# A change to a kernel

A Trainium2 kernel in Tile for eight cores. Each change is traced through the code before it is run; then its result is given, and at the end why.

## The inputs

From the reference program:

~~~python
D_MODEL = 1024
BATCH = 1
SEQ = 1024
DEPTH = 1
N_META = 16
GRID_W = 64
EPS = 1e-6
MLA_HEADS = 8
MLA_NOPE = 128
MLA_ROPE = 64
MLA_V = 128
MLA_Q_RANK = 256
MLA_KV_RANK = 256
MLA_WIDTH = MLA_HEADS * MLA_V
ROPE_BASE = 10000.0
Q_BLOCK = 128
NA_HEADS = 16
NA_HEAD_DIM = 64
NA_WIDTH = NA_HEADS * NA_HEAD_DIM
NA_WIN_R = 8
NA_WIN_C = 16
D_INNER = MLA_WIDTH + NA_WIDTH
IN_SIZES = (MLA_Q_RANK, MLA_KV_RANK, MLA_ROPE, MLA_WIDTH, NA_WIDTH, NA_WIDTH, NA_WIDTH, NA_WIDTH)
D_IN_PROJ = sum(IN_SIZES)
kernel_name = "hybrid_mla_neighbourhood_attention_encoder_layer"
_drawn_inputs = setup_float32
def setup_float32(seed: int = 0) -> dict:
    key = jax.random.key(0)
    ks = jax.random.split(key, 20)
    f32 = jnp.float32
    def nrm(k, shape, scale):
        return jax.random.normal(k, shape, f32) * scale
    def gain(k, shape):
        return 1.0 + 0.05 * jax.random.normal(k, shape, f32)
    return {
        "x": jax.random.normal(ks[0], (BATCH, SEQ, D_MODEL), f32),
        "meta_tokens": nrm(ks[1], (N_META, D_MODEL), 1.0),
        "norm_w": gain(ks[2], (DEPTH, D_MODEL)),
        "w_in": nrm(ks[3], (DEPTH, D_MODEL, D_IN_PROJ), D_MODEL ** -0.5),
        "q_lat_norm_w": gain(ks[4], (DEPTH, MLA_Q_RANK)),
        "kv_lat_norm_w": gain(ks[5], (DEPTH, MLA_KV_RANK)),
        "w_uq": nrm(ks[6], (DEPTH, MLA_Q_RANK, MLA_HEADS * (MLA_NOPE + MLA_ROPE)), MLA_Q_RANK ** -0.5),
        "w_ukv": nrm(ks[7], (DEPTH, MLA_KV_RANK, MLA_HEADS * (MLA_NOPE + MLA_V)), MLA_KV_RANK ** -0.5),
        "mla_qn_w": gain(ks[8], (DEPTH, MLA_NOPE)),
        "mla_qpe_w": gain(ks[9], (DEPTH, MLA_ROPE)),
        "mla_kn_w": gain(ks[10], (DEPTH, MLA_NOPE)),
        "mla_kpe_w": gain(ks[11], (DEPTH, MLA_ROPE)),
        "na_q_norm_w": gain(ks[12], (DEPTH, NA_HEAD_DIM)),
        "na_k_norm_w": gain(ks[13], (DEPTH, NA_HEAD_DIM)),
        "na_rel_bias": nrm(ks[14], (DEPTH, NA_HEADS, 2 * NA_WIN_R - 1, 2 * NA_WIN_C - 1), 0.5),
        "na_meta_bias": nrm(ks[15], (DEPTH, NA_HEADS, N_META), 0.5),
        "w_out": nrm(ks[16], (DEPTH, D_INNER, D_MODEL), D_INNER ** -0.5),
    }
def setup_float32(seed=0):
    import zlib
    import numpy as np
    out = dict(_drawn_inputs(seed))
    spreads = {}
    factors = {'norm_w': 7.907,
     'q_lat_norm_w': 8.0,
     'kv_lat_norm_w': 8.0,
     'mla_qn_w': 8.0,
     'mla_qpe_w': 8.0,
     'mla_kn_w': 8.0,
     'mla_kpe_w': 8.0,
     'na_q_norm_w': 8.0,
     'na_k_norm_w': 8.0,
     'na_meta_bias': 5.907}
    for name, (base, spread) in spreads.items():
        noise = np.random.default_rng([zlib.crc32(name.encode()), seed]).standard_normal(out[name].shape)
        drawn = base * np.exp(spread * noise) if base else spread * noise
        out[name] = jnp.asarray(drawn.astype(out[name].dtype))
    for name, factor in factors.items():
        out[name] = (out[name] * factor).astype(out[name].dtype)
    return out
def setup_inputs():
    return {k: jnp.asarray(v).astype(jnp.bfloat16) for k, v in setup_float32(0).items()}
~~~

## The kernel

This version passes the check below. Parts that the changes do not touch are left out, as marked.

~~~python
import numpy as np
import ml_dtypes
import concourse.bass as bass
from concourse import mybir
from concourse import replica_groups as RG
from contextlib import ExitStack
ALU = mybir.AluOpType
AF = mybir.ActivationFunctionType
AX = mybir.AxisListType
BF = mybir.dt.bfloat16
FH = mybir.dt.float16
F32 = mybir.dt.float32
EPS = 1e-6
ALL = [list(range(8))]
# ... lines 15 to 29 left out
    ident = np.eye(128)
# ... lines 31 to 35 left out
    c0 = np.clip(c - 8, 0, 48)
# ... lines 37 to 47 left out
def kernel(tc, ins, outs):
# ... lines 49 to 60 left out
    with ExitStack() as st:
        cp = st.enter_context(tc.sbuf_pool(name="const", bufs=1))
        wk = st.enter_context(tc.sbuf_pool(name="work", bufs=3))
        sm = st.enter_context(tc.sbuf_pool(name="small", bufs=8))
# ... lines 65 to 69 left out
        def S(shape=(128, 512)):
            return sp_.tile(list(shape), F32, name="s")
        def O(shape):
            return op_.tile(list(shape), F32, name="o")
        def TP(dt):
            return tpp.tile([128, 8, 128], dt, name="tp")
# ... lines 76 to 78 left out
        E = mybir.EngineType
        manual = tc.manual_schedule(engines={E.PE, E.DVE, E.Activation, E.Pool, E.SP})
        manual.__enter__()
        x_own = T([128, 1024], BF, "x_own")
# ... lines 83 to 86 left out
        ident = const[:, 0:128]
        identh = const[:, 128:256].bitcast(FH)
# ... lines 89 to 117 left out
        rope_q = T([128, 8, 128], F32, "rope_q")
# ... lines 119 to 123 left out
        late1.append(sdma(out=rope_q[:], in_=rope_d[16:1040, :].rearrange("(t p) c -> p t c", p=128)))
        wo = T([128, 16, 1024], BF, "wo")
# ... lines 126 to 131 left out
        for i, nm_ in ((6, "na_q_norm_w"), (7, "na_k_norm_w")):
# ... lines 133 to 141 left out
        NP = 4
        PNI = [T([128, 640], BF, f"pni{i}") for i in range(NP)]
        PNE = [T([128, 640], BF, f"pne{i}") for i in range(NP)]
        PM = [T([128, 1152], BF, f"pm{i}") for i in range(2)]
        Vm = T([128, 9, 129], BF, "Vm")
        qpe = T([128, 8, 128], FH, "qpe")
        rrel = T([64, 2, 16], BF, "rrel")
        lw = T([128, 5], F32, "lw")
        kTz = T([128, 2, 1040], FH, "kTz")
        Vna = T([128, 8, 2, 65], BF, "Vna")
        Vx = T([128, 5, 2, 65], BF, "Vx")
        gT = [T([128, 1024], BF, f"gT{i}") for i in range(2)]
        th = T([128, 512], F32, "th")
        qkn = T([128, 9, 256], FH, "qkn")
        jkn = [T([128, 4, 65], F32, f"jkn{i}") for i in range(2)]
        jkm = [T([128, 3, 129], F32, f"jkm{i}") for i in range(2)]
# ... lines 158 to 179 left out
        def rsq(dst, src, n, p=128, eps=True):
            t_ = sm.tile([128, 4], F32, name="ln_t")
            nc.scalar.activation(t_[0:p, 0:n], src, AF.Ln, bias=epsT[0:p, :] if eps else 0.0)
            nc.scalar.activation(dst, t_[0:p, 0:n], AF.Exp, scale=-0.5)
        sndh = T([128, 8, 128], FH, "sndh")
        hT = T([128, 8, 8, 128], FH, "hT")
# ... lines 186 to 217 left out
        every = T([128, 8, 5, 128], FH, "every")
        msn = T([128, 5, 16], FH, "msn")
        with tc.collective(replica_groups=ALL, shared_outs=[hT[:], every[:]], sems=2) as cc:
            inc = cc.remote_dma_broadcast_einops(hT[:], sndh[:], remote_sem=cc.sems[0], repeat="R p a f -> S p R a f")
            cc.wait_inc(cc.sems[0], inc, acquire=[hT[:]])
# ... lines 223 to 233 left out
            def rope_w(dst, tab, w, n, eng=nc.vector):
                p = tab.shape[0]
                eng.tensor_tensor(dst[:, :, 0:64], tab[:, :, 0:64], w.unsqueeze(1).to_broadcast([p, n, 64]), op=ALU.mult)
                eng.tensor_tensor(dst[:, :, 64:96], tab[:, :, 64:96],
                                        w[:, 32:64].unsqueeze(1).to_broadcast([p, n, 32]), op=ALU.mult)
                eng.tensor_tensor(dst[:, :, 96:128], tab[:, :, 96:128],
                                        w[:, 0:32].unsqueeze(1).to_broadcast([p, n, 32]), op=ALU.mult)
            def rope_apply(dst, src, tab, p, n, eng=nc.vector):
                t1 = cp.tile([128, n, 64], F32, name=f"rope1_{n}", tag=f"rope1_{n}")
                t2 = cp.tile([128, n, 64], F32, name=f"rope2_{n}", tag=f"rope2_{n}")
                eng.tensor_tensor(t1[0:p], src, tab[:, :, 0:64], op=ALU.mult)
                eng.tensor_tensor(t2[0:p, :, 0:32], src[:, :, 32:64], tab[:, :, 64:96], op=ALU.mult)
                eng.tensor_tensor(t2[0:p, :, 32:64], src[:, :, 0:32], tab[:, :, 96:128], op=ALU.mult)
                eng.tensor_tensor(dst, t1[0:p], t2[0:p], op=ALU.add)
# ... lines 248 to 250 left out
            def lat_mm(lhs, p, with_q):
                pb = S()
                pk = O([128, 64])
                c0 = 0 if with_q else 256
# ... lines 255 to 258 left out
            def lat_stats(pb, pk, p, with_q):
                ms = T([128, 3], F32, f"lat_ms{p}")
                tot = T([128, 3], F32, f"lat_tot{p}")
                jk = wk.tile([128, 256], F32, name="jk256")
                i0 = 0 if with_q else 1
                for i, (src, n) in enumerate([(pb[0:p, 0:256], 256), (pb[0:p, 256:512], 256), (pk[0:p], 64)]):
                    if i >= i0:
                        sq = nc.scalar.activation(jk[0:p, 0:n], src, AF.Square, scale=n ** -0.5, accum_out=ms[0:p, i:i + 1])
                rsq(tot[0:p, i0:3], ms[0:p, i0:3], 3 - i0, p)
                return tot, sq
            def lat_norm(pb, pk, tot, p, ropetab, with_q):
                ln = T([128, 640], FH, f"lat_n{p}")
                nc.vector.memset(ln[0:p, 576:640], 0.0)
                nc.scalar.activation(ln[0:p, 256:512], pb[0:p, 256:512], AF.Copy, scale=tot[0:p, 1:2])
                kp = T([128, 1, 64], F32, f"kp{p}")
                nc.vector.tensor_scalar(kp[0:p, 0, :], pk[0:p], tot[0:p, 2:3], None, ALU.mult)
                if with_q:
                    nc.vector.tensor_scalar(ln[0:p, 0:256], pb[0:p, 0:256], tot[0:p, 0:1], None, ALU.mult)
                rope_apply(ln[0:p, 512:576].unsqueeze(1), kp[0:p], ropetab, p, 1)
                return ln
            def lat_tr(ln, p, dst, with_q):
                tp = TP(FH)
                b0 = 0 if with_q else 2
                for i in range(b0, 5):
                    nc.tensor.transpose(tp[:, i, 0:p], ln[0:p, i * 128:(i + 1) * 128], identh[0:p, 0:p])
                return nc.vector.tensor_tensor(dst[:, b0:5, :], tp[:, b0:5, 0:p],
                                               lw[:, b0:5].unsqueeze(2).to_broadcast([128, 5 - b0, p]), op=ALU.mult)
            X = T([128, 32, 64], BF, "X")
            def toep_mm(q):
                pb = S([128, 16, 32])
                for kc in range(16):
                    o = 63 - (q * 16 + kc)
                    nc.tensor.matmul(pb[:, kc, :], lhsT=anti[:, o:o + 128], rhs=rrel[:].rearrange("p a b -> p (a b)"), start=True, stop=True)
                return pb
            def toep_ev(q, pb):
                nc.vector.tensor_tensor(X[:, :, q * 16:(q + 1) * 16].rearrange("p a k -> p k a"), pb[:],
                                        mask[:, q * 16:(q + 1) * 16].unsqueeze(2).to_broadcast([128, 16, 32]), op=ALU.add)
            pb, pk = lat_mm(sndh, 128, True)
            late_memsets()
            hm_ = h_norm(xm[:], 16, ssqm)
            tpb = [toep_mm(0), toep_mm(1)]
            tot, sq = lat_stats(pb, pk, 128, True)
            for d in late0:
                after(sq, d)
            toep_ev(0, tpb[0])
            ln = lat_norm(pb, pk, tot, 128, rope_own[:], True)
            toep_ev(1, tpb[1])
            h_transpose(hm_, 16, hm)
            ev = lat_tr(ln, 128, snd, True)
            for d in late1:
                after(ev, d)
            inc = cc.remote_dma_broadcast_einops(every[:], snd[:], remote_sem=cc.sems[1], repeat="R p a f -> S p R a f")
            cc.wait_inc(cc.sems[1], inc, acquire=[every[:]])
        tpb = [toep_mm(2), toep_mm(3)]
        toep_ev(2, tpb[0])
        toep_ev(3, tpb[1])
        pb, pk = lat_mm(hm, 16, False)
        tot, sq = lat_stats(pb, pk, 16, False)
        ln = lat_norm(pb, pk, tot, 16, rmw[:], False)
        lat_tr(ln, 16, msn, False)
        Xf = X[:].rearrange("p (h i) k -> p h (i k)", h=2)
        XI = T([128, 2, 592], BF, "XI")
        for hh in range(2):
            nc.gpsimd.tensor_copy(XI[:, hh, 0:576], Xf[:, hh, 3 * 64:12 * 64])
            nc.gpsimd.tensor_copy(XI[:, hh, 576:592], mb[:, hh, :])
            nc.gpsimd.memset(XI[0:64, hh, 512:576], -30000.0)
            nc.gpsimd.memset(XI[64:128, hh, 0:64], -30000.0)
        qT = T([128, 1024], FH, "qT")
        qnT = T([128, 1024], FH, "qnT")
        qpT = T([128, 1024], FH, "qpT")
        knT = T([128, 1040], FH, "knT")
        mq = T([128, 9, 2, 128], FH, "mq")
        qpr = T([128, 8, 64], F32, "qpr")
        yT = [sndh[:].bitcast(BF), h_[:].bitcast(BF).rearrange("p (a b) -> p a b", b=128)]
        yr = [T([128, 8, 128], BF, f"yr{i}") for i in range(2)]
        smx = T([128, 8, 16], F32, "smx")
# ... lines 335 to 371 stand in the diff
            def cp(self):
# ... lines 373 to 388 stand in the diff
                                        self.pb[0:p, 0:256].rearrange("p (a b) -> p a b", b=64),
                                        self.r[0:p].unsqueeze(2).to_broadcast([p, 4, 64]), op=ALU.mult)
# ... lines 391 to 408 stand in the diff
                    return
# ... lines 410 to 428 stand in the diff
                self.pb = pb = S([128, 448])
                if t < 8:
                    for b in range(2):
                        nc.tensor.matmul(pb[:, 0:192], lhsT=src[:, b, :], rhs=wuq[:, b, :], start=b == 0, stop=b == 1)
                for b in range(2):
                    mm = nc.tensor.matmul(pb[0:p, 192:448], lhsT=src[:, 2 + b, 0:p], rhs=wukv[:, b, :], start=b == 0, stop=b == 1)
                if t == 0:
                    for d in late2:
                        after(mm, d)
# ... lines 438 to 444 stand in the diff
                else:
                    nc.scalar.activation(jk[0:p, 1, 0:128], pb[0:p, 192:320], AF.Square)
            def red(self):
                p, jk = self.p, self.jk
                self.ms = ms = sm.tile([128, 4], F32, name="ms4")
                if self.t < 8:
                    nc.vector.tensor_reduce(ms[:, 0:3], jk[:], AX.X, ALU.add)
                else:
# ... lines 453 to 681 stand in the diff
~~~

## The check

Each version is built for the chip and then run in the instruction-level simulator with its race detector on. The run must end, and the outputs must be finite and agree with the reference within bounds. A version can fail by a data race, a semaphore race, a deadlock, NaN or inf, wrong values, a read of memory that it has not written, or a refusal by the build. The simulator fills memory that was never written with NaN and refuses most reads of bytes that still belong to an earlier tile. Tile gives a tile its slot at its first write; tiles of one tag take their slots in the order in which the code first writes them, while other ready work may be reordered; a deadlock over slots is found when the kernel is built.

## Change 1, to the kernel above

~~~diff
--- before.py
+++ after.py
@@ -335,37 +335,101 @@
         nmx = T([128, 8], F32, "nmx")
         vmeta = T([16, 2, 64], BF, "vmeta")
         EDGE = {0: 7, 1: 5, 6: 3, 7: 1}
-        cnt = {"i": 0, "e": 0, "m": 0}
+        cnt = {"i": 0, "e": 0, "m": 0, "jkn": 0, "jkm": 0}
         flat = lambda ap: ap.rearrange("p a b -> p (a b)")
+        OPS = {}
+        CAP = dict(s=4, tp=2, op=2, sb=3, ptn=3, ptm=3, y=3, pi=4, pe=4, pm=2, jkn=2, jkm=2, th=1)
+        class Op:
+            def __init__(self, name, eng, dur, fn, deps, alloc, use):
+                self.name, self.eng, self.dur, self.fn = name, eng, dur, fn
+                self.deps = [d if isinstance(d, tuple) else (d, None) for d in deps]
+                self.alloc, self.use = alloc, use
+                OPS[name] = self
         class Unit:
-            def a(self): pass
-            def b0(self): pass
-            def b1(self): pass
-            def c(self): pass
-            def dp(self): pass
-            def dn(self): pass
-            def sq(self): pass
-            def red(self): pass
-            def cp(self): pass
-            def le(self): pass
-            def dq(self): pass
-            def ta(self): pass
-            def tc_(self): pass
-            def dv(self): pass
-            def e(self): pass
-            def f(self): pass
+            def op(self, key, eng, dur, deps=(), alloc=(), use=(), fn=None):
+                nm = self.nm_
+                own = lambda h: nm + "/" + h
+                deps = [(d if isinstance(d, tuple) else d if "." in d else nm + "." + d) for d in deps]
+                Op(nm + "." + key, eng, dur, fn or getattr(self, key), deps,
+                   [(a.split(":")[0], own(a.split(":")[1])) for a in alloc],
+                   [own(u) for u in use] + [own(a.split(":")[1]) for a in alloc])
+        def schedule(ops, start):
+            prio = {o.name: i for i, o in enumerate(ops)}
+            uses = {}
+            for o in ops:
+                for h in o.use:
+                    uses[h] = uses.get(h, 0) + 1
+            freed, log = {}, {p: [] for p in CAP}
+            fin, begin = {}, {}
+            queues = {e: [o for o in ops if o.eng == e] for e in "PAVG"}
+            free = {e: start for e in "PAVG"}
+            now, left = start, len(ops)
+            while left:
+                nxt = []
+                for e in "PAVG":
+                    if free[e] > now + 1e-9:
+                        nxt.append(free[e])
+                        continue
+                    for o in queues[e]:
+                        t = 0.0
+                        for d, lat in o.deps:
+                            if d not in fin:
+                                t = None
+                                break
+                            if lat is None:
+                                lat = 0.03 if OPS[d].eng == e == "P" else 0.15
+                            t = max(t, fin[d] + lat)
+                        if t is None:
+                            continue
+                        for i, (p, h) in enumerate(o.alloc):
+                            k = len(log[p]) - CAP[p] + sum(x[0] == p for x in o.alloc[:i])
+                            if k >= 0:
+                                if uses[log[p][k]]:
+                                    t = None
+                                    break
+                                t = max(t, freed[log[p][k]] + 0.15)
+                        if t is None:
+                            continue
+                        if t > now + 1e-9:
+                            nxt.append(t)
+                            continue
+                        begin[o.name], fin[o.name] = now, now + o.dur
+                        free[e] = now + o.dur
+                        nxt.append(free[e])
+                        for p, h in o.alloc:
+                            log[p].append(h)
+                        for h in o.use:
+                            uses[h] -= 1
+                            freed[h] = max(freed.get(h, 0), fin[o.name])
+                        queues[e].remove(o)
+                        left -= 1
+                        break
+                assert nxt, [(e, [o.name for o in queues[e]][:4]) for e in "PAVG"]
+                now = min(nxt)
+            return sorted(ops, key=lambda o: (begin[o.name], prio[o.name])), begin, fin
         class InQKV(Unit):
             def __init__(self, t):
                 self.t, self.p = t, (128 if t < 8 else 16)
+                self.nm_ = f"I{t}"
+                self.op("a", "P", 1.62, alloc=["s:pb"])
+                self.op("sq", "A", 0.264, ["a"], ["jkn:jk"], ["pb"])
+                self.op("cp", "A", 0.158, ["a"], use=["pb"])
+                self.op("red", "V", 0.34, ["sq"], use=["jk"])
+                self.op("ln", "A", 0.1, ["red"])
+                self.op("ex", "A", 0.1, ["ln"])
+                self.op("dn", "V", 0.335, ["ex"], use=["pb"])
+                if t >= 4:
+                    self.op("vx", "G", 0.92 if t == 8 else 0.23, ["cp"])
             def a(self):
                 self.pb = S()
                 for k in range(8):
                     l = hT[:, self.t, k, :] if self.t < 8 else hm[:, k, :]
                     nc.tensor.matmul(self.pb[0:self.p, 0:384], lhsT=l, rhs=wn[:, k, 0:384], start=k == 0, stop=k == 7)
             def sq(self):
-                t, p, pb = self.t, self.p, self.pb
-                jk = self.jk = jkn[t % 2]
-                nc.scalar.activation(jk[0:p, :, 0:64], pb[0:p, 0:256].rearrange("p (a b) -> p a b", b=64), AF.Square)
+                p = self.p
+                self.jk = jkn[cnt["jkn"] % 2]
+                cnt["jkn"] += 1
+                nc.scalar.activation(self.jk[0:p, :, 0:64], self.pb[0:p, 0:256].rearrange("p (a b) -> p a b", b=64), AF.Square)
             def red(self):
                 self.ms = sm.tile([128, 4], F32, name="ms4")
                 nc.vector.tensor_reduce(self.ms[0:self.p], self.jk[0:self.p], AX.X, ALU.add)
@@ -373,16 +437,22 @@
                 t = self.t
                 v = self.pb[0:self.p, 256:384].rearrange("p (h d) -> p h d", h=2)
                 nc.scalar.copy(Vna[:, t, :, 0:64] if t < 8 else vmeta[:], v)
+            def vx(self):
+                t = self.t
                 if t == 8:
                     for i in range(4):
                         nc.gpsimd.tensor_copy(Vx[64:80, i, :, 0:64], vmeta[:])
                     nc.gpsimd.tensor_copy(Vx[0:16, 4, :, 0:64], vmeta[:])
-                elif t >= 4:
+                else:
                     nc.gpsimd.tensor_copy(Vx[0:64, t - 4, :, :], Vna[0:64, t, :, :])
-            def le(self):
+            def ln(self):
+                p = self.p
+                self.lt = sm.tile([128, 4], F32, name="ln_t")
+                nc.scalar.activation(self.lt[0:p], self.ms[0:p], AF.Ln)
+            def ex(self):
                 p = self.p
                 self.r = sm.tile([128, 4], F32, name="r4")
-                rsq(self.r[0:p], self.ms[0:p], 4, p, eps=False)
+                nc.scalar.activation(self.r[0:p], self.lt[0:p], AF.Exp, scale=-0.5)
             def dn(self):
                 t, p = self.t, self.p
                 nc.vector.tensor_tensor(qkn[0:p, t, :].rearrange("p (a b) -> p a b", b=64),
@@ -391,18 +461,28 @@
         class InG(Unit):
             def __init__(self, half, q):
                 self.half, self.q = half, q
+                self.nm_ = f"G{half}{q}"
+                self.op("a", "P", 2.15, GDEP, ["s:pg"])
+                self.op("th_", "A", 0.5 + (1.3 if half == 0 and q == 0 else 0), ["a"] + LNS, ["th:th"], ["pg"])
+                self.op("g", "V", 0.6, ["th_"], use=["pg", "th"])
             def a(self):
                 self.pg = S()
                 c0 = 512 - self.half * 128
                 for k in range(8):
                     nc.tensor.matmul(self.pg[:], lhsT=wn[:, k, c0:c0 + 128], rhs=hT[:, self.q * 4:self.q * 4 + 4, k, :], start=k == 0, stop=k == 7)
-            def c(self):
+            def th_(self):
                 nc.scalar.activation(th[:], self.pg[:], AF.Tanh, scale=0.5)
+            def g(self):
                 nc.vector.scalar_tensor_tensor(gT[self.half][:, self.q * 512:self.q * 512 + 512], th[:], 1.0, self.pg[:], ALU.add, ALU.mult)
         class QKT(Unit):
             def __init__(self, t, n):
                 self.t, self.n = t, n
-            def ta(self):
+                self.nm_ = f"Q{t}"
+                self.op("a", "P", 0.075 * n * (1 if t == 8 else 2), [f"I{t + i}.dn" for i in range(n)], ["tp:tp"])
+                if t < 8:
+                    self.op("q", "A", 0.145 + 0.107 * n, ["a"], use=["tp"])
+                self.op("k", "V", 0.13 + 0.134 * n, ["a"], use=["tp"])
+            def a(self):
                 self.tp = TP(FH)
                 if self.t == 8:
                     nc.tensor.transpose(self.tp[:, 0, 0:16], qkn[0:16, 8, 128:256], identh[0:16, 0:16])
@@ -410,19 +490,31 @@
                 for j in range(2):
                     for i in range(self.n):
                         nc.tensor.transpose(self.tp[:, j * 4 + i, :], qkn[:, self.t + i, j * 128:j * 128 + 128], identh)
-            def tc_(self):
+            def q(self):
+                n = self.n
+                nc.scalar.activation(qT[:, self.t * 128:(self.t + n) * 128], flat(self.tp[:, 0:n, :]), AF.Copy, scale=wq2[:, 1:2])
+            def k(self):
                 tp, n = self.tp, self.n
                 if self.t == 8:
                     nc.vector.tensor_copy(kTz[0:64, 0, 1024:1040], tp[0:64, 0, 0:16])
                     nc.vector.tensor_copy(kTz[64:128, 1, 1024:1040], tp[64:128, 0, 0:16])
                     return
                 sl = slice(self.t * 128, (self.t + n) * 128)
-                nc.scalar.activation(qT[:, sl], flat(tp[:, 0:n, :]), AF.Copy, scale=wq2[:, 1:2])
                 nc.vector.tensor_copy(kTz[0:64, 0, sl], flat(tp[0:64, 4:4 + n, :]))
                 nc.vector.tensor_copy(kTz[64:128, 1, sl], flat(tp[64:128, 4:4 + n, :]))
         class Up(Unit):
             def __init__(self, t):
                 self.t, self.p = t, (128 if t < 8 else 16)
+                self.nm_ = f"U{t}"
+                self.op("a", "P", 0.46, ["AT27.x"] if t < 8 else (), alloc=["s:pb"])
+                self.op("sq", "A", 0.37, ["a"], ["jkm:jk"], ["pb"])
+                self.op("cp", "A", 0.158, ["a"], use=["pb"])
+                self.op("red", "V", 0.472, ["sq"], use=["jk"])
+                self.op("ln", "A", 0.1, ["red"])
+                self.op("ex", "A", 0.1, ["ln"])
+                self.op("dn", "V", 0.335, ["ex"], use=["pb"])
+                if t < 8:
+                    self.op("qp", "A", 0.198, ["ex"], use=["pb"])
             def a(self):
                 t, p = self.t, self.p
                 src = every[:, t] if t < 8 else msn
@@ -438,7 +530,8 @@
                 self.qk = pb[:, 0:384].rearrange("p (a b) -> p a b", b=192)[:, :, 0:128]
             def sq(self):
                 p, pb = self.p, self.pb
-                jk = self.jk = jkm[self.t % 2]
+                jk = self.jk = jkm[cnt["jkm"] % 2]
+                cnt["jkm"] += 1
                 if self.t < 8:
                     nc.scalar.activation(jk[:, 0:2, 0:128], self.qk, AF.Square)
                     nc.scalar.activation(jk[:, 2, 0:64], pb[:, 128:192], AF.Square)
@@ -453,229 +546,321 @@
                     nc.vector.tensor_reduce(ms[0:p, 1:2], jk[0:p, 1, :], AX.X, ALU.add)
             def cp(self):
                 nc.scalar.copy(Vm[0:self.p, self.t, 0:128], self.pb[0:self.p, 320:448])
-            def le(self):
-                p = self.p
+            def ln(self):
+                p, sl = self.p, slice(0, 3) if self.t < 8 else slice(1, 2)
+                self.lt = sm.tile([128, 4], F32, name="ln_t")
+                nc.scalar.activation(self.lt[0:p, sl], self.ms[0:p, sl], AF.Ln)
+            def ex(self):
+                p, sl = self.p, slice(0, 3) if self.t < 8 else slice(1, 2)
                 self.r = sm.tile([128, 4], F32, name="r4")
-                sl = slice(0, 3) if self.t < 8 else slice(1, 2)
-                rsq(self.r[0:p, sl], self.ms[0:p, sl], sl.stop - sl.start, p, eps=False)
+                nc.scalar.activation(self.r[0:p, sl], self.lt[0:p, sl], AF.Exp, scale=-0.5)
             def dn(self):
                 t, p, r = self.t, self.p, self.r
                 if t < 8:
                     nc.vector.tensor_tensor(mq[:, t], self.qk, r[:, 0:2].unsqueeze(2).to_broadcast([128, 2, 128]), op=ALU.mult)
-                    nc.scalar.activation(qpr[:, t, :], self.pb[:, 128:192], AF.Copy, scale=r[:, 2:3])
                 else:
                     nc.vector.tensor_scalar(mq[0:p, t, 1, :], self.pb[0:p, 192:320], r[0:p, 1:2], None, ALU.mult)
+            def qp(self):
+                nc.scalar.activation(qpr[:, self.t, :], self.pb[:, 128:192], AF.Copy, scale=self.r[:, 2:3])
         class UpT(Unit):
             def __init__(self, g):
                 self.g = g
-            def ta(self):
+                self.nm_ = f"T{g}"
+                if g == 2:
+                    self.op("a", "P", 0.08, ["U8.dn"], ["tp:tp"])
+                    self.op("k", "V", 0.08, ["a"], use=["tp"])
+                    return
+                us = [4 * g + i for i in range(4)]
+                self.op("ro", "G", 2.3, ["RW.x"] + [f"U{u}.qp" for u in us])
+                self.op("a", "P", 0.6, [f"U{u}.dn" for u in us], ["tp:tp"])
+                self.op("q", "A", 0.571, ["a"], use=["tp"])
+                self.op("k", "V", 0.331, ["a"], use=["tp"])
+                self.op("b", "P", 0.3, ["ro"], ["tp:tq"])
+                self.op("kb", "V", 0.331, ["b"], use=["tq"])
+            def ro(self):
+                g = self.g
+                rope_apply(qpe[:, g * 4:g * 4 + 4, 0:64], qpr[:, g * 4:g * 4 + 4, :], rope_q[:, g * 4:g * 4 + 4, :], 128, 4, nc.gpsimd)
+            def a(self):
                 g = self.g
                 self.tp = tp = TP(FH)
                 if g == 2:
                     nc.tensor.transpose(tp[:, 0, 0:16], mq[0:16, 8, 1, :], identh[0:16, 0:16])
                     return
-                for i in range(4):
-                    nc.tensor.transpose(tp[:, i, :], mq[:, g * 4 + i, 0, :], identh)
-                for i in range(4):
-                    nc.tensor.transpose(tp[:, 4 + i, :], mq[:, g * 4 + i, 1, :], identh)
-            def tc_(self):
+                for j in range(2):
+                    for i in range(4):
+                        nc.tensor.transpose(tp[:, j * 4 + i, :], mq[:, g * 4 + i, j, :], identh)
+            def q(self):
+                sl = slice(self.g * 512, self.g * 512 + 512)
+                nc.scalar.activation(qnT[:, sl], flat(self.tp[:, 0:4, :]), AF.Copy, scale=wq2[:, 0:1])
+            def k(self):
                 g, tp = self.g, self.tp
                 if g == 2:
                     nc.vector.tensor_copy(knT[:, 1024:1040], tp[:, 0, 0:16])
                     return
-                sl = slice(g * 512, g * 512 + 512)
-                nc.scalar.activation(qnT[:, sl], flat(tp[:, 0:4, :]), AF.Copy, scale=wq2[:, 0:1])
-                nc.vector.tensor_copy(knT[:, sl], flat(tp[:, 4:8, :]))
-                rope_apply(qpe[:, g * 4:g * 4 + 4, 0:64], qpr[:, g * 4:g * 4 + 4, :], rope_q[:, g * 4:g * 4 + 4, :], 128, 4, nc.gpsimd)
-            def dq(self):
-                g = self.g
-                if g == 2:
-                    return
-                tp = TP(FH)
+                nc.vector.tensor_copy(knT[:, g * 512:g * 512 + 512], flat(tp[:, 4:8, :]))
+            def b(self):
+                self.tq = TP(FH)
                 for i in range(4):
-                    nc.tensor.transpose(tp[:, i, :], qpe[:, g * 4 + i, :], identh)
-                nc.vector.tensor_copy(qpT[:, g * 512:g * 512 + 512], flat(tp[:, 0:4, :]))
-        class RopeW(Unit):
-            def c(self):
-                rope_w(rope_q[:], rope_q[:], pewf[:, 0, :], 8, nc.gpsimd)
+                    nc.tensor.transpose(self.tq[:, i, :], qpe[:, self.g * 4 + i, :], identh)
+            def kb(self):
+                nc.vector.tensor_copy(qpT[:, self.g * 512:self.g * 512 + 512], flat(self.tq[:, 0:4, :]))
+        class Misc(Unit):
+            def __init__(self, nm, eng, dur, fn, deps=()):
+                self.nm_ = nm
+                self.op("x", eng, dur, deps, fn=fn)
         class NA(Unit):
+            half = 0
             def __init__(self, t):
                 self.t = t
+                self.sa, self.P, self.tp, self.PT = [None, None], [None, None], [None, None], [None, None]
                 self.edge = t in EDGE
-                self.t0 = min(max(t - 2, 0), 4)
-            def a(self):
-                t, t0 = self.t, self.t0
-                lhs = qT[:, t * 128:(t + 1) * 128]
+                self.t0 = t0 = min(max(t - 2, 0), 4)
+                self.n = 528 if self.edge else 592
+                self.nm_ = f"N{t}"
+                hi = t0 + 4 + (0 if self.edge else 1)
+                need = sorted({"Q8.k"} | {f"Q{q}.{c}" for q, n in QT for c in "qk" if q < hi and q + n > t0})
+                need += LAST
+                LAST[:] = [f"N{t}.a1"]
+                self.op("ar", "P", 0.12, need, ["op:rem"])
+                self.op("a0", "P", 0.28, need, ["s:s0"])
+                self.op("a1", "P", 0.28, need, ["s:s1"])
+                self.op("b0", "V", 0.2 if self.edge else 0.32, ["ar"], ["sb:b0", "sb:b1"], ["rem"])
+                self.op("b1", "V", 0.61, ["a0", (f"N{t}.b0", 0.0)], use=["s0", "b0"])
+                self.op("b2", "V", 0.61, ["a1", (f"N{t}.b0", 0.0)], use=["s1", "b1"])
+                self.op("mn", "V", 0.071, ["b0", "b1", "b2"])
+                pk = "pe" if self.edge else "pi"
+                for hh in range(2):
+                    self.op(f"c{hh}", "A", 0.63 if self.edge else 0.68, ["mn"], [f"{pk}:p{hh}"], [f"b{hh}"], fn=lambda hh=hh: self.c(hh))
+                    self.op(f"dp{hh}", "P", 0.36, [f"c{hh}"], [f"tp:t{hh}", f"ptn:pt{hh}"], [f"p{hh}"], fn=lambda hh=hh: self.dp(hh))
+                self.op("pc0", "A", 0.584, ["dp0"], use=["t0", "pt0"])
+                self.op("pc1", "V", 0.398, ["dp1"], use=["t1", "pt1"])
+                v = [f"I{t0 + i}.cp" for i in range(4)] + ["I8.vx"] + ([] if self.edge else [f"I{t0 + 4}.vx"])
+                self.op("e", "P", 0.42, ["pc0", "pc1"] + v, ["op:o2"], ["pt0", "pt1"])
+                self.op("ri_", "V", 0.077, ["e"], use=["o2"])
+                self.op("y0", "A", 0.4, ["ri_"], ["y:y"], ["o2"])
+                self.op("f", "P", 0.08, ["y0"], ["tp:tf"], ["y"])
+                self.op("fe", "V", 0.2, ["f", f"G0{t // 4}.g"], use=["tf"])
+            def ar(self):
+                lhs = qT[:, self.t * 128:(self.t + 1) * 128]
+                t0 = self.t0
                 self.rem = O([128, 2, 80])
                 for hh in range(2):
                     if not self.edge:
                         nc.tensor.matmul(self.rem[:, hh, 0:64], lhsT=lhs, rhs=kTz[:, hh, t0 * 128 + 512:t0 * 128 + 576], start=True, stop=True)
                     nc.tensor.matmul(self.rem[:, hh, 64:80], lhsT=lhs, rhs=kTz[:, hh, 1024:1040], start=True, stop=True)
-                self.sa = []
-                for hh in range(2):
-                    sa = S()
-                    nc.tensor.matmul(sa[:], lhsT=lhs, rhs=kTz[:, hh, t0 * 128:t0 * 128 + 512], start=True, stop=True)
-                    self.sa.append(sa)
+            def am(self, hh):
+                self.sa[hh] = S()
+                nc.tensor.matmul(self.sa[hh][:], lhsT=qT[:, self.t * 128:(self.t + 1) * 128],
+                                 rhs=kTz[:, hh, self.t0 * 128:self.t0 * 128 + 512], start=True, stop=True)
+            def a0(self):
+                self.am(0)
+            def a1(self):
+                self.am(1)
             def bias(self, hh):
-                e = self.edge
-                b1 = Xf[:, hh, EDGE[self.t] * 64:EDGE[self.t] * 64 + 512] if e else XI[:, hh, 0:512]
+                b1 = Xf[:, hh, EDGE[self.t] * 64:EDGE[self.t] * 64 + 512] if self.edge else XI[:, hh, 0:512]
                 nc.vector.tensor_tensor_reduce(self.sb[hh][:, 0:512], self.sa[hh][:], b1, -1.0, 3.0e38, ALU.add, ALU.min, self.nm[:, hh, 0:1])
             def b0(self):
-                e = self.edge
-                self.n = n = 528 if e else 592
+                e, n = self.edge, self.n
                 self.sb = [wk.tile([128, 592], F32, name="sbias") for _ in range(2)]
                 self.nm = nm = sm.tile([128, 2, 3], F32, name="nmn")
                 for hh in range(2):
                     b2 = mb[:, hh, :] if e else XI[:, hh, 512:592]
                     s2 = self.rem[:, hh, 64:80] if e else self.rem[:, hh, :]
                     nc.vector.tensor_tensor_reduce(self.sb[hh][:, 512:n], s2, b2, -1.0, 3.0e38, ALU.add, ALU.min, nm[:, hh, 1:2])
+            def b1(self):
                 self.bias(0)
-            def b1(self):
+            def b2(self):
                 self.bias(1)
+            def mn(self):
                 nc.vector.tensor_tensor(self.nm[:, :, 2:3], self.nm[:, :, 0:1], self.nm[:, :, 1:2], op=ALU.min)
-            def c(self):
-                self.P = []
-                for hh in range(2):
-                    k = "e" if self.edge else "i"
-                    P = (PNE if self.edge else PNI)[cnt[k] % NP]
-                    cnt[k] += 1
-                    nc.scalar.activation(P[:, 0:self.n], self.sb[hh][:, 0:self.n], AF.Exp, bias=self.nm[:, hh, 2:3], scale=-1.0)
-                    self.P.append(P)
-            def dp(self):
-                self.tp = []
-                self.PT = [wk.tile([128, 5, 128], BF, name="ptn") for _ in range(2)]
-                for hh in range(2):
-                    tp = TP(BF)
-                    for j in range(5):
-                        nc.tensor.transpose(tp[:, j, :], self.P[hh][:, j * 128:(j + 1) * 128], ident)
-                    self.tp.append(tp)
+            def c(self, hh):
+                k = "e" if self.edge else "i"
+                P = self.P[hh] = (PNE if self.edge else PNI)[cnt[k] % NP]
+                cnt[k] += 1
+                nc.scalar.activation(P[:, 0:self.n], self.sb[hh][:, 0:self.n], AF.Exp, bias=self.nm[:, hh, 2:3], scale=-1.0)
+            def dp(self, hh):
+                self.PT[hh] = wk.tile([128, 5, 128], BF, name="ptn")
+                tp = self.tp[hh] = TP(BF)
+                for j in range(5):
+                    nc.tensor.transpose(tp[:, j, :], self.P[hh][:, j * 128:(j + 1) * 128], ident)
+            def pc0(self):
                 nc.scalar.copy(self.PT[0][:], self.tp[0][:, 0:5, :])
-            def dv(self):
+            def pc1(self):
                 nc.vector.tensor_copy(self.PT[1][:], self.tp[1][:, 0:5, :])
             def e(self):
-                t = self.t
-                o2 = O([128, 2, 65])
+                o2 = self.o2 = O([128, 2, 65])
                 for hh in range(2):
                     for j in range(5):
-                        rhs = Vna[:, self.t0 + j, hh, :] if j < 4 else Vx[:, 4 if self.edge else t - 2, hh, :]
+                        rhs = Vna[:, self.t0 + j, hh, :] if j < 4 else Vx[:, 4 if self.edge else self.t - 2, hh, :]
                         nc.tensor.matmul(o2[:, hh, :], lhsT=self.PT[hh][:, j, :], rhs=rhs, start=j == 0, stop=j == 4)
-                ri = sm.tile([128, 2], F32, name="ri")
-                nc.vector.reciprocal(ri[:], flat(o2[:, :, 64:65]))
+            def ri_(self):
+                self.ri = sm.tile([128, 2], F32, name="ri")
+                nc.vector.reciprocal(self.ri[:], flat(self.o2[:, :, 64:65]))
+            def y0(self):
                 self.y = wk.tile([128, 128], BF, name="yn")
                 for hh in range(2):
-                    nc.scalar.activation(self.y[:, hh * 64:hh * 64 + 64], o2[:, hh, 0:64], AF.Copy, scale=ri[:, hh:hh + 1])
-            half = 0
+                    nc.scalar.activation(self.y[:, hh * 64:hh * 64 + 64], self.o2[:, hh, 0:64], AF.Copy, scale=self.ri[:, hh:hh + 1])
             def f(self):
-                tp = TP(BF)
-                nc.tensor.transpose(tp[:, 0, :], self.y[:], ident)
-                nc.vector.tensor_tensor(yT[self.half][:, self.t, :], tp[:, 0, :], gT[self.half][:, self.t * 128:self.t * 128 + 128], op=ALU.mult)
+                self.tf = TP(BF)
+                nc.tensor.transpose(self.tf[:, 0, :], self.y[:], ident)
+            def fe(self):
+                nc.vector.tensor_tensor(yT[self.half][:, self.t, :], self.tf[:, 0, :], gT[self.half][:, self.t * 128:self.t * 128 + 128], op=ALU.mult)
         class MetaS(Unit):
-            def ta(self):
+            def __init__(self):
+                self.nm_ = "MS"
+                self.op("a", "P", 0.8, ["T0.q", "T1.q", "T2.k", "T0.kb", "T1.kb"], ["op:ob"])
+                self.op("c", "A", 0.158, ["a"], use=["ob"])
+                self.op("r", "V", 0.202, ["c"])
+            def a(self):
                 self.ob = ob = O([128, 8, 16])
                 for t in range(8):
                     ql = slice(t * 128, (t + 1) * 128)
                     nc.tensor.matmul(ob[:, t, :], lhsT=qnT[:, ql], rhs=knT[:, 1024:1040], start=True, stop=False)
                     nc.tensor.matmul(ob[:, t, :], lhsT=qpT[:, ql], rhs=msn[:, 4, :], start=False, stop=True)
-            def tc_(self):
+            def c(self):
                 nc.scalar.copy(smx[:], self.ob[:])
+            def r(self):
                 nc.vector.tensor_reduce(nmx[:], smx[:], AX.X, ALU.max, negate=True)
         class MLA(Unit):
             half = 1
             def __init__(self, t):
                 self.t = t
-            def a(self):
+                self.sc, self.tp = [None, None], [None, None]
+                self.nm_ = f"M{t}"
+                prev = list(LAST)
+                LAST[:] = [f"M{t}.a1"]
+                for c in range(2):
+                    self.op(f"a{c}", "P", 0.54, [f"T{t // 4}.q", f"T{t // 4}.kb", f"T{c}.k"] + prev, [f"s:s{c}"], fn=lambda c=c: self.a(c))
+                self.op("b0", "V", 0.6, ["a0"], use=["s0"])
+                self.op("b1", "V", 0.6, ["a1", (f"M{t}.b0", 0.0)], use=["s1"])
+                self.op("b2", "V", 0.13, ["b0", "b1", "MS.r"])
+                self.op("c0", "A", 0.571, ["b2"], ["pm:p"], ["s0"], fn=lambda: self.c(0))
+                self.op("c1", "A", 0.771, ["b2", "c0"], use=["s1", "p"], fn=lambda: self.c(1))
+                self.op("dp0", "P", 0.29, ["c0"], ["tp:t0", "ptm:pt"], ["p"], fn=lambda: self.dp(0))
+                self.op("dp1", "P", 0.36, ["c1", "dp0"], ["tp:t1"], ["p", "pt"], fn=lambda: self.dp(1))
+                self.op("pc0", "A", 0.478, ["dp0"], use=["t0", "pt"])
+                self.op("pc1", "V", 0.398, ["dp1"], use=["t1", "pt"])
+                self.op("e", "P", 0.62, ["pc0", "pc1"], ["op:o2"], ["pt"])
+                self.op("ri_", "V", 0.077, ["e"], use=["o2"])
+                self.op("y0", "A", 0.25, ["ri_"], ["y:y"], ["o2"])
+                self.op("f", "P", 0.08, ["y0"], ["tp:tf"], ["y"])
+                self.op("fe", "V", 0.2, ["f", f"G1{t // 4}.g"], use=["tf"])
+            def a(self, c):
                 ql = slice(self.t * 128, (self.t + 1) * 128)
-                self.sc = sc = [S(), S()]
-                for c in range(2):
-                    nc.tensor.matmul(sc[c][:], lhsT=qnT[:, ql], rhs=knT[:, c * 512:(c + 1) * 512], start=True, stop=False)
-                    nc.tensor.matmul(sc[c][:], lhsT=qpT[:, ql], rhs=every[:, c * 4:(c + 1) * 4, 4, :], start=False, stop=True)
+                sc = self.sc[c] = S()
+                nc.tensor.matmul(sc[:], lhsT=qnT[:, ql], rhs=knT[:, c * 512:(c + 1) * 512], start=True, stop=False)
+                nc.tensor.matmul(sc[:], lhsT=qpT[:, ql], rhs=every[:, c * 4:(c + 1) * 4, 4, :], start=False, stop=True)
             def b0(self):
                 self.nm = sm.tile([128, 3], F32, name="nmm")
                 nc.vector.tensor_reduce(self.nm[:, 0:1], self.sc[0][:], AX.X, ALU.max, negate=True)
             def b1(self):
+                nc.vector.tensor_reduce(self.nm[:, 1:2], self.sc[1][:], AX.X, ALU.max, negate=True)
+            def b2(self):
                 nm = self.nm
-                nc.vector.tensor_reduce(nm[:, 1:2], self.sc[1][:], AX.X, ALU.max, negate=True)
                 nc.vector.scalar_tensor_tensor(nm[:, 2:3], nm[:, 0:1], nm[:, 1:2], nmx[:, self.t:self.t + 1], ALU.min, ALU.min)
-            def c(self):
-                self.P = P = PM[cnt["m"] % 2]
-                cnt["m"] += 1
-                for c in range(2):
-                    nc.scalar.activation(P[:, c * 512:(c + 1) * 512], self.sc[c][:], AF.Exp, bias=self.nm[:, 2:3])
-                nc.scalar.activation(P[:, 1024:1040], smx[:, self.t, :], AF.Exp, bias=self.nm[:, 2:3])
-            def dp(self):
-                self.PT = wk.tile([128, 9, 128], BF, name="ptm")
-                self.tp = []
-                for h in range(2):
-                    tp = TP(BF)
-                    for j in range(4 + h):
-                        nc.tensor.transpose(tp[:, j, :], self.P[:, (h * 4 + j) * 128:(h * 4 + j + 1) * 128], ident)
-                    self.tp.append(tp)
+            def c(self, c):
+                if c == 0:
+                    self.P = PM[cnt["m"] % 2]
+                    cnt["m"] += 1
+                P = self.P
+                nc.scalar.activation(P[:, c * 512:(c + 1) * 512], self.sc[c][:], AF.Exp, bias=self.nm[:, 2:3])
+                if c == 1:
+                    nc.scalar.activation(P[:, 1024:1040], smx[:, self.t, :], AF.Exp, bias=self.nm[:, 2:3])
+            def dp(self, h):
+                if h == 0:
+                    self.PT = wk.tile([128, 9, 128], BF, name="ptm")
+                tp = self.tp[h] = TP(BF)
+                for j in range(4 + h):
+                    nc.tensor.transpose(tp[:, j, :], self.P[:, (h * 4 + j) * 128:(h * 4 + j + 1) * 128], ident)
+            def pc0(self):
                 nc.scalar.copy(self.PT[:, 0:4, :], self.tp[0][:, 0:4, :])
-            def dv(self):
+            def pc1(self):
                 nc.vector.tensor_copy(self.PT[:, 4:9, :], self.tp[1][:, 0:5, :])
             def e(self):
-                o2 = O([128, 129])
+                o2 = self.o2 = O([128, 129])
                 for j in range(9):
                     nc.tensor.matmul(o2[:], lhsT=self.PT[:, j, :], rhs=Vm[:, j, :], start=j == 0, stop=j == 8)
-                ri = sm.tile([128, 2], F32, name="ri")
-                nc.vector.reciprocal(ri[:, 0:1], o2[:, 128:129])
+            def ri_(self):
+                self.ri = sm.tile([128, 2], F32, name="ri")
+                nc.vector.reciprocal(self.ri[:, 0:1], self.o2[:, 128:129])
+            def y0(self):
                 self.y = wk.tile([128, 128], BF, name="yn")
-                nc.scalar.activation(self.y[:], o2[:, 0:128], AF.Copy, scale=ri[:, 0:1])
-            f = NA.f
-        I, G, U, N, M = InQKV, InG, Up, NA, MLA
-        steps = [[I(8)], [I(0)], [I(1)], [I(2), U(8)], [I(3), U(0)], [I(4), U(1), QKT(8, 1)], [I(5), U(2), QKT(0, 4)],
-                 [N(0), U(3)], [I(6), U(4), QKT(4, 2), RopeW()], [N(1), U(5)], [I(7), U(6), UpT(2)], [N(2), U(7), G(0, 0), UpT(0)],
-                 [N(3), QKT(6, 2)], [N(4), UpT(1), G(0, 1)], [N(5), G(1, 0)], [N(6), G(1, 1)]]
-        n1 = len(steps)
-        steps += [[MetaS(), M(0)], [N(7)]] + [[M(i)] for i in range(1, 8)]
-        order = [("dq", 2), ("t", 0), ("a", 0), ("sq", 0), ("red", 0), ("cp", 0), ("le", 0), ("dn", 0),
-                 ("b0", 0), ("dp", 2), ("b1", 0), ("dv", 2), ("c", 0), ("e", 3), ("f", 4)]
-        def run_step(i):
-            for st_, lag in order:
-                if 0 <= i - lag < len(steps):
-                    for u in steps[i - lag]:
-                        if st_ == "t":
-                            u.ta()
-                            u.tc_()
-                            continue
-                        getattr(u, st_)()
-                        if st_ == "f" and isinstance(u, NA) and u.t == 7:
-                            exchange(0)
-                        if st_ == "f" and isinstance(u, MLA) and u.t == 7:
-                            exchange(1)
+                nc.scalar.activation(self.y[:], self.o2[:, 0:128], AF.Copy, scale=self.ri[:, 0:1])
+            f, fe = NA.f, NA.fe
+        class OutP(Unit):
+            def __init__(self, q):
+                self.q = q
+                self.nm_ = f"O{q}"
+                self.op("a", "P", 1.05, [("X0.x", 3.0)], [f"s:p{q}"])
+            def a(self):
+                q = self.q
+                pbs[q] = S([128, 256])
+                for R in range(8):
+                    nc.tensor.matmul(pbs[q][:], lhsT=yr[0][:, R, :], rhs=wo[:, 8 + R, q * 256:(q + 1) * 256], start=R == 0, stop=False)
         def exchange(i):
+            cc = ccs[0]
             inc = cc.remote_dma_broadcast_einops(yr[i][:], yT[i], remote_sem=cc.sems[i], rearrange="R p S f -> S p R f")
             cc.wait_inc(cc.sems[i], inc, acquire=[yr[i][:]])
-        for i in range(n1):
-            run_step(i)
+        fin = hT[:].rearrange("p r k f -> p r (k f)").bitcast(BF)
+        def enter():
+            ccs.append(st2.enter_context(tc.collective(replica_groups=ALL, shared_outs=[fin, yr[0][:], yr[1][:]], sems=6)))
+        I, U, N, M = InQKV, Up, NA, MLA
+        QT = [(0, 4), (4, 2), (6, 2)]
+        LNS = [f"{a}.ex" for a in [f"I{i}" for i in range(9)] + [f"U{i}" for i in range(9)]]
+        GDEP = ["U7.red"]
+        LAST = []
+        build = {
+            "AT27": lambda: Misc("AT27", "G", 0.01, lambda: None, []),
+            "RW": lambda: Misc("RW", "G", 2.6, lambda: rope_w(rope_q[:], rope_q[:], pewf[:, 0, :], 8, nc.gpsimd), [("AT27.x", 2.0)]),
+            "EN": lambda: Misc("EN", "G", 0.5, enter, [f"G{h}{q}.a" for h in range(2) for q in range(2)] + ["T0.ro", "T1.ro"]),
+            "X0": lambda: Misc("X0", "G", 1.0, lambda: exchange(0), ["EN.x"] + [f"N{t}.fe" for t in range(8)]),
+            "X1": lambda: Misc("X1", "G", 1.0, lambda: exchange(1), ["X0.x"] + [f"M{t}.fe" for t in range(8)]),
+            "MS": MetaS,
+        }
+        for t in range(9):
+            build[f"I{t}"] = lambda t=t: InQKV(t)
+            build[f"U{t}"] = lambda t=t: Up(t)
+        for t in range(8):
+            build[f"N{t}"] = lambda t=t: NA(t)
+            build[f"M{t}"] = lambda t=t: MLA(t)
+        for t, n in QT + [(8, 1)]:
+            build[f"Q{t}"] = lambda t=t, n=n: QKT(t, n)
+        for g in range(3):
+            build[f"T{g}"] = lambda g=g: UpT(g)
+        for h in range(2):
+            for q in range(2):
+                build[f"G{h}{q}"] = lambda h=h, q=q: InG(h, q)
+        for q in range(4):
+            build[f"O{q}"] = lambda q=q: OutP(q)
+        ORDER = ("AT27 RW I8 I0 I1 I2 U8 I3 U0 I4 U1 Q8 T2 Q0 I5 U2 N0 U3 I6 U4 Q4 T0 N1 U5 I7 U6 N2 U7 G00 Q6 N3 T1 "
+                 "N4 G01 N5 G10 N6 G11 EN MS M0 N7 X0 M1 M2 M3 M4 M5 M6 M7 O0 O1 O2 O3 X1").split()
+        for nm_ in ORDER:
+            build[nm_]()
+        seq, _, _ = schedule(list(OPS.values()), 22.0)
+        st2 = st.enter_context(ExitStack())
+        ccs, pbs = [], [None] * 4
+        for o in seq:
+            o.fn()
         res = [T([128, 256], BF, f"res{c}") for c in range(4)]
-        fin = hT[:].rearrange("p r k f -> p r (k f)").bitcast(BF)
         finq = [fin[:, :, q * 256:(q + 1) * 256] for q in range(4)]
         o_v = out[0].rearrange("(a p) b -> p a b", p=128)
-        with tc.collective(replica_groups=ALL, shared_outs=[fin, yr[0][:], yr[1][:]], sems=6) as cc:
-            pbs = []
-            for i in range(n1, len(steps) + 4):
-                run_step(i)
-                q = i - len(steps)
-                if q >= 0:
-                    pbs.append(S([128, 256]))
-                    for R in range(8):
-                        nc.tensor.matmul(pbs[q][:], lhsT=yr[0][:, R, :], rhs=wo[:, 8 + R, q * 256:(q + 1) * 256], start=R == 0, stop=False)
+        cc = ccs[0]
+        for q in range(4):
+            for R in range(8):
+                nc.tensor.matmul(pbs[q][:], lhsT=yr[1][:, R, :], rhs=wo[:, R, q * 256:(q + 1) * 256], start=False, stop=R == 7)
+            nc.vector.tensor_tensor(res[q][:], pbs[q][:], x_own[:, q * 256:(q + 1) * 256], op=ALU.add)
+        manual.__exit__(None, None, None)
+        for arm in tc.SwitchCoreId(engines=[mybir.EngineType.Pool], n=128):
+            me = arm.logical % 8
+            base = arm.logical - me
+            dst = RG.logical_to_physical_core_id(base, 0)
+            ad = RG.CoreAddress.from_physical(dst)
+            masks = [RG.get_dma_mask_from_physical(RG.logical_to_physical_core_id(base + q, 0), dst) for q in range(8)]
             for q in range(4):
-                for R in range(8):
-                    nc.tensor.matmul(pbs[q][:], lhsT=yr[1][:, R, :], rhs=wo[:, R, q * 256:(q + 1) * 256], start=False, stop=R == 7)
-                nc.vector.tensor_tensor(res[q][:], pbs[q][:], x_own[:, q * 256:(q + 1) * 256], op=ALU.add)
-            manual.__exit__(None, None, None)
-            for arm in tc.SwitchCoreId(engines=[mybir.EngineType.Pool], n=128):
-                me = arm.logical % 8
-                base = arm.logical - me
-                dst = RG.logical_to_physical_core_id(base, 0)
-                ad = RG.CoreAddress.from_physical(dst)
-                masks = [RG.get_dma_mask_from_physical(RG.logical_to_physical_core_id(base + q, 0), dst) for q in range(8)]
+                cc.remote_dma(finq[q][:, me, :], res[q][:], remote_sem=cc.sems[2 + q], pid=ad.pnc, routing_id=ad.rid, dma_engine_mask=masks[me])
+            if me == 0:
                 for q in range(4):
-                    cc.remote_dma(finq[q][:, me, :], res[q][:], remote_sem=cc.sems[2 + q], pid=ad.pnc, routing_id=ad.rid, dma_engine_mask=masks[me])
-                if me == 0:
-                    for q in range(4):
-                        cc.wait_inc(cc.sems[2 + q], sum(bin(m).count("1") for m in masks), acquire=[finq[q]])
+                    cc.wait_inc(cc.sems[2 + q], sum(bin(m).count("1") for m in masks), acquire=[finq[q]])
+        st2.close()
         for q in range(4):
             sdma(out=o_v[:, :, q * 256:(q + 1) * 256], in_=finq[q])
~~~

### Trace

1. Hunks in order.
 - `cnt` gains "jkn" and "jkm". `OPS`, `CAP`, `Op`, `Unit.op` and `schedule` replace the empty methods.
 - InQKV, InG, QKT, Up, UpT: stages split into ops. `jkn`/`jkm` are picked by counter, `ln_t` is allocated in the unit, and `vx` splits from `cp`.
 - RopeW becomes Misc "RW".
 - NA and MLA: split into ops, touching tags s, o, tp, sbias, nmn, nmm, ptn, ptm, yn, ri and arrays PNI, PNE, PM.
 - OutP: four pending `S` tiles in `pbs`.
 - The collective over `fin`, `yr` is entered by op "EN" and closed by `st2.close()`. The step table becomes `ORDER` and a simulated schedule.

2. Is the emitted order a legal program order? The sort is by `(begin[o.name], prio[o.name])`. An op begins only when `t` is at most `now`, with `t = max(t, fin[d] + lat)`. Every duration is positive (least 0.01, AT27), so even `(f"N{t}.b0", 0.0)` puts b1 strictly after b0. Every declared dependency is therefore emitted first, and Tile makes the semaphores from that order. What remains are undeclared dependencies and slots.

3. Does the pool model match real slots? For sb, cap 3, N0 logs entries 0 and 1. N1's pair gives k = 2-3 = -1, then 2-3+1 = 0, so N0/b0 must be freed. The third pair, N2's (len 4), gives k = 1 and 2: N0/b1 and N1/b0. That agrees with `wk` at bufs=3. Each of s, tp, op, sb, y, pi, pe, pm, jkn, jkm is allocated by one engine only, so the log order equals emission order.

4. PTN is charged at `dp`, but its first write is `pc0` (ScalarE) or `pc1` (VectorE). Can the write order break a slot? The fourth tile, N1.pt1, has k = 0 and waits for N0.pt0, whose last use is N0.e, and N0.e also ends pt1. The sixth, N2.pt1, waits on N1.pt0, which ends at N1.e with pt1. Swapped first writes within a pair change which of two slots comes first, and both end at the same op. For ptm there is one tile per unit and three slots. No cycle.

5. `sm` has bufs=8 and no cap in the model. ms4, ln_t and r4 live between `red` and `dn`/`qp`, while the unit still holds `pb`, and s has four slots, so few are live. nmn lives from b0 to c, bounded by sbias; nmm lives while its unit's score tiles are held; ri lives while o2 is held, two slots. All are under eight.

6. Score reads, run by hand. N0: t0=0, edge, hi=4, so Q0 and Q8. N2: t0=0, hi=5, so Q0 and Q4; its columns 512:576 belong to tile 4, in Q4. N4: t0=2, hi=7, so Q0, Q4, Q6. N7: t0=4, hi=8, so Q4, Q6. Each query tile t lies in the same set. Every read of qT and kTz is preceded by `q` and `k`.

7. Value reads. N2 uses `Vx[:, 0]`, from `I4.vx` plus `I8.vx`; N5 has t0=3 and uses Vx 3, from I7.vx. Edge units use slot 4, from I8.vx. The `v` list names those, and `I{t0+i}.cp` for the four Vna tiles.

8. `M.e` reads all nine `Vm` tiles but names only pc0 and pc1. Could U7.cp be emitted later? U7.cp lists `use=["pb"]`, so U7's s slot is not free until cp has run. More than four S allocations lie between U7 and the late M units (four G tiles, then N pairs), and no M allocation passes the four-deep log until those slots end. G needs `U7.red`, and M0 needs `N6.a1` through LAST, which follows N3 to N6. So `cp` precedes.

9. MLA inputs: a0/a1 wait on T's `q`, `kb` and both `T{c}.k`; b2 waits on MS.r, which follows MS.c, so `smx` and `nmx` are written. MS waits on T0.q, T1.q, both kb and T2.k. `ro` waits on RW.x and the four `qp`. The gates wait on G.g before `fe`.

10. Norm statistics. I: the reduce writes four columns, and `self.lt[0:p]` reads four. U8 writes column 1 and `sl = slice(1, 2)` reads column 1. The counter-chosen jkn/jkm are used by one sq/red pair under cap 2. U8 overwrites only `jk[0:p, 1, 0:128]`, columns every unit rewrites. The initialisation of columns 64 and 128 is left out; the old code also used both buffers of each.

11. When is hT taken over? `fin` aliases hT. EN waits on all four G.a. I7.a is not listed, but it has no dependency, comes before U7 in priority and wants the same s pool on the same queue, so P takes it before U7.a, and G follows U7.red. All hT reads are emitted before `enter`.

12. The Pool queue: X0 holds a `wait_inc`. Does anything X0 needs sit behind it? X0 needs every N.fe, hence every vx; `ro` precedes EN. Of the scheduled Pool ops, only X1 follows. X0's senders do not depend on O ops, and every core emits the same order, so a PE wait on `yr[0]` is met.

13. OutP: `alloc` puts p{q} in use once, so the model frees it after `O.a`, while the real tile lives until the final add. Would a later S allocation want that slot? That needs an O emitted before some M.a. O has no priority over M, and both need the same log head. M(k+3).a0 could miss only the 0.03 gap after M(k+2).a1. For O to slip in there, M(k+1).s0 must already be free; then dp0(k+1) is ready by the same `c0` time (both fin+0.15) and outranks O, provided a tp slot is free. After dp0 the gap has passed and M(k+3).a0 outranks O. Only a tp shortage at that instant would let O in, and even one such O would clash only if its slot came round again before the end. The four O tiles otherwise fill exactly four slots, and nothing allocates S after them.

14. Is the schedule itself stuck anywhere? The tightest loop is N.e needing an op slot that `rem` holds. `b0` frees rem once sb is free, sb is freed by c, and c needs P buffers four deep whose `dp` for the earlier unit is done. `e` outranks the next `ar`. The loop unwinds.

15. Names: `fn or getattr(self, key)` finds a method for each key; InG's `self.q` and OutP's `self.q` shadow no op key of theirs. `st2`, `ccs`, `pbs` are set before `o.fn()` runs. New operands repeat the old instruction forms; GpSimd still touches only SBUF. The PSUM group in `pbs` stays open across ops but has its bank to itself. The skill's rule that `first_mm` clears a whole bank therefore harms nothing.

16. Weighing: no certain fault. The riskiest access is the pending `pbs` tiles, closed by the priority of M.a over O on one queue and pool; a tp shortage leaves some doubt, which would be a slot deadlock. Next is `Vm` in `M.e`, closed by `use=["pb"]` on cp. The forecast is a pass.

Verdict before the run: it passes the check (chance of passing: 79 in 100).

### Result

The version passed the check.

## Why change 1 passed

A near version deadlocked:

~~~text
concourse.bass_interp.DeadlockException: Deadlock detected!
Tile o_1156 (needed by I-1157, InstMatmult from kernel.py::649) is waiting for a slot of tag 'o' (without tag= or offset=, a tile's tag is its name) of pool 'op' (bufs=2); all of that tag's slots are held by o_1121, o_1130.
Tile sbias_1147 (needed by I-1150, InstCustomDveAnt from kernel.py::669) is waiting for a slot of tag 'sbias' (without tag= or offset=, a tile's tag is its name) of pool 'work' (bufs=3); all of that tag's slots are held by sbias_1095, sbias_1096, sbias_1146.
If the tiles on a line above must be live at the same time, raise bufs= for their tag or give some of them another tag.
[cut]
~~~

From that version to this one (the hunks that bear on the fault; 6 others are left out):

~~~diff
--- before.py
+++ after.py
@@ -382,6 +382,6 @@
                         if t is None:
                             continue
-                        for p, h in o.alloc:
-                            k = len(log[p]) - CAP[p]
+                        for i, (p, h) in enumerate(o.alloc):
+                            k = len(log[p]) - CAP[p] + sum(x[0] == p for x in o.alloc[:i])
                             if k >= 0:
                                 if uses[log[p][k]]:
~~~

The riskiest point is `b0` of NA: one op takes two `sbias` tiles from a pool with `bufs=3`. `schedule` emits a fixed order, so it must not place `b0` until both tiles can be had. The line that ensures this is `k = len(log[p]) - CAP[p] + sum(x[0] == p for x in o.alloc[:i])`. With two entries logged it gives -1 and 0; with four, 1 and 2. The second tile thus has its own predecessor to wait for.

The near version used `k = len(log[p]) - CAP[p]` for both tiles: -1 twice, then 1 twice. It checked one slot and took two. Its message shows that state: `sbias_1147` waits in an `InstCustomDveAnt` (a reduce of `b0`, the only op in the printed code that makes `sbias` tiles), while `sbias_1095`, `sbias_1096` and its partner `sbias_1146` hold the three slots. Likely the older pair's `mn` stood behind this `b0` on the vector queue, so their `c` ops could not release a slot. `o_1156`, likely the `rem` of a later `ar`, then waits on two `o` tiles stuck in the same chain.

The deciding rule, that a tile takes its slot at its first write, comes from the check's text; the slot count comes from the code and the message. The 6 other hunks between the two versions are not printed, and what they do alone is not run.

On a chip. No chip run of this version is shown, and a pass in the simulator leaves that open.

The trace in hindsight. The forecast was right, and step 3 decided it: its -1 and 0, then 1 and 2, recount exactly, and the 0 and the 2 are the values the near version lacked. Steps 12 and 13 each contain a wrong claim, but neither changes the verdict. Step 8 is loosely argued: the four-deep log alone does not place `U7.cp` before `M.e`; firmer is that every M needs `MS.r`, hence `T1.q` and `U7.dn`, and `cp` outranks `ln` on the scalar queue. Step 12's premise, a wait on the Pool queue, is false, since `cc.wait_inc` as called here only declares a count and holds no engine; later accesses to `yr` wait. Step 13's claim that only a `tp` shortage could let an early `O.a` in is too strong: `dp0` might also lack a `ptm` slot, or have run already, before `M(k+2).a1`, and then nothing in the argument holds `O.a` back in the 0.03 gap. That doubt was left to a guess, and the pass settles it for this schedule. Steps 10 and 13 lean on left-out initialisation and pool lines.

To carry over. When a hand-written scheduler models tile slots and one op takes several tiles of a tag, check that its admission test counts the tiles already taken by that same op, by working the index for the first pairs.
